# A change to a kernel

A Trainium2 kernel in raw Bass. Each change is traced through the code before it is run; then its result is given, and at the end why.

## The inputs

From the reference program:

~~~python
D_MODEL = 1024
BATCH = 1
SEQ = 256
DEPTH = 2
HEAD_DIM = 64
N_Q_HEADS = 8
N_KV_HEADS = 2
GQA_GROUP = N_Q_HEADS // N_KV_HEADS
ATTN_WIDTH = N_Q_HEADS * HEAD_DIM
KV_WIDTH = N_KV_HEADS * HEAD_DIM
QKV_COLS = ATTN_WIDTH + 2 * KV_WIDTH
CONV_WIDTH = D_MODEL - ATTN_WIDTH
IN_COLS = QKV_COLS + 3 * CONV_WIDTH
D_FF = 2752
BLOCK = 128
WINDOW = 128
N_BUCKETS = 32
MAX_DISTANCE = 128
GRID_W = 64
ROPE_THETA = 10000.0
SHORT_K = 3
HYENA_EMB = 33
HYENA_FILTER_WIDTH = 64
HYENA_MIN_DECAY = math.log(1e-2) / 0.3
HYENA_MAX_DECAY = math.log(1e-2) / 1.5
EPS = 1e-6
NEG_INF = -1e30
N_EVEN = (DEPTH + 1) // 2
N_ODD = DEPTH // 2
N_HEADS = D_MODEL // HEAD_DIM
A_HEADS = N_HEADS // 2
A_BRANCHES = ((128, 1), (512, 4), (2048, 16))
B_HEADS = N_HEADS - A_HEADS
B_Q_RANK = D_MODEL // 4
IDX_HEADS = 8
IDX_DIM = 32
TOPK_MAX = 256
C_HEADS = N_HEADS
C_KV_HEADS = C_HEADS // 8
C_WINDOW = 128
D_FF_2 = 2816
NUM_BUCKETS = 32
MAX_DISTANCE_2 = 2048
N_EVEN_2 = (DEPTH + 1) // 2
def setup_inputs(seed=0):
    out = dict(first_inputs(seed))
    for name, value in second_inputs(seed + 1).items():
        if name != "x":
            out[name + "_2"] = value
    return out
def setup_inputs(seed=0):
    import zlib
    import numpy as np
    out = dict(_drawn_inputs(seed))
    spreads = {}
    factors = {'rel_table': 2.869,
     'a_qk_g': 8.0,
     'a_sink': 8.0,
     'b_conv_b': 5.644,
     'c_qk_g': 8.0,
     'd_conv_b': 3.372,
     'd_f_b1': 3.349,
     'd_f_b2': 3.477,
     'd_f_b3': 3.146,
     'd_f_freq': 4.665,
     'final_g_2': 2.867,
     'hyb_cq_g_2': 4.24,
     'swa_sinks_2': 4.274}
    for name, (base, spread) in spreads.items():
        noise = np.random.default_rng([zlib.crc32(name.encode()), seed]).standard_normal(out[name].shape)
        drawn = base * np.exp(spread * noise) if base else spread * noise
        out[name] = __import__('jax').numpy.asarray(drawn.astype(out[name].dtype))
    for name, factor in factors.items():
        out[name] = (out[name] * factor).astype(out[name].dtype)
    return out
~~~

## The kernel

This version passes the check below. Parts that the changes do not touch are left out, as marked.

~~~python
import math
from contextlib import ExitStack
import numpy as np
import concourse.bass as bass
from concourse import mybir
F32 = mybir.dt.float32
BF16 = mybir.dt.bfloat16
ALU = mybir.AluOpType
ACT = mybir.ActivationFunctionType
AX = mybir.AxisListType
P = 128
D = 1024
KD = D // P
S = 256
TT = S // P
NFF = 22
# ... lines 17 to 28 left out
LAG = 2
NMOD = 18
# ... lines 31 to 50 left out
STAGES = [("ffn", 66), ("ab", 26), ("ffn", 66), ("ffn", 66), ("cd", 26), ("ffn", 66),
          ("ffn", 66), ("hy", 33), ("ffn", 66), ("ffn", 66), ("sw", 18), ("ffn", 66)]
FIRST = []
# ... lines 54 to 61 left out
        f, after = FIRST[i], FIRST[i] + -(-blocks // 3)
# ... lines 63 to 70 left out
ENTRY, STEPS, OWN, LEAVE = split_groups()
BEGIN = [(0, 0), (0, 1), (1, 0), (1, 1), (0, 2)]
SPLITS = list(BEGIN)
for _i, (_kind, _blocks) in enumerate(STAGES):
    SPLITS += ENTRY[_i]
    if _kind == "ffn":
        for _j in range(NFF):
            SPLITS += STEPS[_i, _j]
    else:
        SPLITS += OWN[_i] + LEAVE[_i]
SPLITS = [(t, b) for t, b in SPLITS if t < NT]
SPLIT_NO = {s: n + 1 for n, s in enumerate(SPLITS)}
DOWN_NO = {t: n for n, t in enumerate(sorted(t for t, b in SPLITS if b == 2))}
DOWN_TRIPLES = sorted(DOWN_NO)
def spread(first, last, slots):
# ... lines 86 to 93 stand in the diff
    "cd": dict(chunks=18, values={5}),
    "hy": dict(chunks=23, values={8, 9, 10, 11, 18, 19, 20, 21}),
    "sw": dict(chunks=10, values={9}),
}
PAIRS = {
    "hy": [(c, 4 + c, 8 + c, (2 * c, 2 * c + 1), None, c) for c in range(4)]
# ... lines 100 to 117 left out
def build(nc, stream, wmod, par, cst, cst0, xT, crow, out):
    scratch = nc.dram_tensor("bias_rows", (4, 16, 512), F32)
    with ExitStack() as ctx:
        def sb(name, shape, dt=F32):
            return ctx.enter_context(nc.sbuf_tensor(name, shape, dt))
        def sem(name):
            return ctx.enter_context(nc.semaphore(name))
# ... lines 125 to 131 left out
        ones = sb("ones", [P, P])
        x = sb("x", [P, KD, S])
        sq = sb("sq", [P, KD, S])
        proj = sb("proj", [P, 23, S])
        h_hi = sb("h_hi", [P, KD, S], BF16)
        h_lo = sb("h_lo", [P, KD, S], BF16)
        a_hi = sb("a_hi", [P, LAG + 1, S], BF16)
        a_lo = sb("a_lo", [P, LAG + 1, S], BF16)
# ... lines 140 to 145 left out
        modT = sb("modT", [P, NMOD, KD])
        ada = sb("ada", [P, 3, KD])
        rs = sb("rs", [P, S])
        gu = sb("gu", [P, 2, 2, S])
# ... lines 150 to 179 left out
        rope_c, rope_s = proj[:, 6:11, :], proj[:, 11:16, :]
        y_tmp = proj[:, 6:10, :].rearrange("p (b c) s -> p b (c s)", b=2)
        def backwards(c):
            return bass.AP(proj[:].tensor, proj[:, c, P - 1:P].offset, [[proj[:].ap[0][0], P], [P, TT], [-1, P]])
        def backwards_qb(c):
            return bass.AP(qb[:].tensor, qb[:, c, P - 1:P].offset, [[qb[:].ap[0][0], P], [P, TT], [-1, P]])
        oh_s = biasT[:].rearrange("p h c -> p (h c)")[:, 0:HOT]
        late_s = sq[:].rearrange("p k s -> p (k s)")[:, 0:CST0_W - HOT]
# ... lines 188 to 193 stand in the diff
        f_sq = f_taps.rearrange("p d t c -> p (d t) c")
        f_sum = qb[:].rearrange("p k s -> p (k s)").rearrange("p (t c) -> p t c", t=TT)
        f_dif = prob[:].rearrange("p b t s -> p (b t s)").rearrange("p (t c) -> p t c", t=TT)
        sig, act_in = gu[:, :, 0, :], gu[:, :, 1, :]
        norm_c = gu[:, 0].rearrange("p a s -> p (a s)")
        ucv = wide[:, 0:3072].rearrange("p (c s) -> p c s", s=S)
# ... lines 200 to 209 left out
        pw = [ctx.enter_context(nc.psum_tensor(f"pw{i}", [P, 512], F32)) for i in range(LAG + 1)]
        pssq = ctx.enter_context(nc.psum_tensor("pssq", [P, 512], F32))
# ... lines 212 to 214 left out
        def pa(name, i=0, w=1, rows=P):
            o, _ = PAR_AT[name]
            return par_s[0:rows, o + i:o + i + w]
# ... lines 218 to 225 left out
        land_load = [sem(f"land_load{i}") for i in range(LAND)]
        down_load = [sem(f"down_load{i}") for i in range(LAND)]
        hi_ready, lo_ready = sem("hi_ready"), sem("lo_ready")
        triple_used = sem("triple_used")
        mod_load = [sem(f"mod_load{i}") for i in range(MODR)]
        mod_used = sem("mod_used")
        cond_in = sem("cond_in")
        taps_out = sem("taps_out")
        sums_set = sem("sums_set")
        spectrum_ready = sem("spectrum_ready")
        decay_in = sem("decay_in")
        mod_done = sem("mod_done")
        par_in, rest_in, cst_in, cst0_in, x_in = sem("par_in"), sem("rest_in"), sem("cst_in"), sem("cst0_in"), sem("x_in")
        ones_set = sem("ones_set")
        cond_done = sem("cond_done")
        filt_mm, filt_dve, filt_act = sem("filt_mm"), sem("filt_dve"), sem("filt_act")
        rows_ready, rows_saved, bias_in = sem("rows_ready"), sem("rows_saved"), sem("bias_in")
        scaled, sum_ready, rsT_mm, rsT_ready = sem("scaled"), sem("sum_ready"), sem("rsT_mm"), sem("rsT_ready")
        sq_ready, ssq_ready = sem("sq_ready"), sem("ssq_ready")
        affine_ready, h_hi_ready, h_ready = sem("affine_ready"), sem("h_hi_ready"), sem("h_ready")
        gu_ready, silu_done, gated_ready = sem("gu_ready"), sem("silu_done"), sem("gated_ready")
        a_hi_ready, act_ready = sem("a_hi_ready"), sem("act_ready")
        x_updated, acc_done = sem("x_updated"), sem("acc_done")
        proj_mm, proj_evac = sem("proj_mm"), sem("proj_evac")
        mix_mm, mix_dve = sem("mix_mm"), sem("mix_dve")
        qk_ready, mask_ready = sem("qk_ready"), sem("mask_ready")
        dve_step = sem("dve_step")
        pair_s, pair_b, pair_e, pair_n = sem("pair_s"), sem("pair_b"), sem("pair_e"), sem("pair_n")
        pair_t, pair_c, pair_v = sem("pair_t"), sem("pair_c"), sem("pair_v")
        pair_oh, pair_o, conv_done = sem("pair_oh"), sem("pair_o"), sem("conv_done")
        conv_base, conv_evac, z_ready = sem("conv_base"), sem("conv_evac"), sem("z_ready")
        zt_mm, zt_copied, spec_mm, y_ready, inv_mm = sem("zt_mm"), sem("zt_copied"), sem("spec_mm"), sem("y_ready"), sem("inv_mm")
        rotg_set = sem("rotg_set")
        val_evac, qb_ready, no_sink_set = sem("val_evac"), sem("qb_ready"), sem("no_sink_set")
# ... lines 260 to 265 stand in the diff
        for i, (kind, _) in enumerate(STAGES):
            if kind == "ffn":
                ffn_no[i] = nf
                nf += 1
            else:
# ... lines 271 to 273 left out
        for i, (kind, _) in enumerate(STAGES):
# ... lines 275 to 277 left out
        NSTAGE = len(STAGES)
        kinds = [kind for kind, _ in STAGES]
        evac_no = {i: n - (12 if i > kinds.index("cd") else 0) - (8 if i > kinds.index("hy") else 0) for i, n in proj_no.items()}
        STAGE_OF = {kind: i for i, (kind, _) in enumerate(STAGES)}
        AFTER = [FIRST[i] + -(-blocks // 3) for i, (_, blocks) in enumerate(STAGES)]
        ROOT = {}
        for i, (kind, _) in enumerate(STAGES):
            ROOT["norm", i] = len(ROOT) + 1
            if kind == "cd":
                ROOT["filter"] = len(ROOT) + 1
            if kind in ("ab", "cd", "hy"):
                ROOT[kind] = len(ROOT) + 1
# ... lines 290 to 295 stand in the diff
            return (pw[0][:], pw[1][:])[HY_BANKED.index(n) % 2]
        def pair_bank(kind, g):
            return 1024 if kind == "cd" else 1024 + g % 2 * 512
        def seen(kind, tt):
            return P if kind in ("hy", "sw") and tt == 0 else S
        block = ctx.enter_context(nc.Block())
        @block.sync
        def _(sp):
# ... lines 304 to 336 left out
            for i, (kind, blocks) in enumerate(STAGES):
                mods = MOD_AT[i] if i in MOD_AT else []
                for n, t in enumerate(range(FIRST[i], AFTER[i])):
                    if n == 1 and i in MOD_AT and i and STAGES[i - 1][0] != "ffn":
                        sp.wait_ge(triple_used, FIRST[i])
# ... lines 342 to 352 left out
            for k in range(0, KD, 2):
                sp.wait_ge(affine_ready, KD * 6 + k + 2)
# ... lines 355 to 357 left out
        def _(pool):
# ... lines 359 to 361 left out
            g.memset(ones[:], 1.0).then_inc(ones_set, 1)
# ... lines 363 to 377 left out
        def _(pe):
            mm = nc.tensor.matmul
            def await_triple(t, blocks=3):
                pe.wait_ge(lo_ready, SPLIT_NO[t, blocks - 1])
            def product(o, lhs, rhs, start, stop):
                mm(o, lhs[0], rhs[0], start=start, stop=False, skip_group_check=True)
                mm(o, lhs[0], rhs[1], start=False, stop=False, skip_group_check=True)
                return mm(o, lhs[1], rhs[0], start=False, stop=stop, skip_group_check=True)
            def weights(t, b, i, j, n=P):
                return [r[:, t % RING, b, i * n + j.start:i * n + j.stop] for r in (ring_hi, ring_lo)]
            def hidden(k, j=slice(0, S)):
                return [h_hi[:, k, j], h_lo[:, k, j]]
            def filter_start():
                pe.wait_ge(rest_in, 16)
                pe.wait_ge(cst0_in, 16)
                for i, (tab, o, n) in enumerate((("tab1", 0, 8), ("tab2", 0, 8), ("tab2", 8, 8), ("tab2", 0, 16))):
                    mm(acc[0:n, i * 512:(i + 1) * 512], pa(tab, o, n, 33), oh_s[0:33, i * 512:(i + 1) * 512],
                       start=True, stop=True).then_inc(filt_mm, 1)
            def filter_layer(l):
                if l:
# ... lines 398 to 403 stand in the diff
                pe.wait_ge(filt_act, 3)
                if n:
                    pe.wait_ge(taps_out, n)
                mm(pssq[:], fh(2)[:, (n % 2) * P:(n % 2 + 1) * P], pa("fw4", (n // 2) * 512, 512, 64),
# ... lines 408 to 414 stand in the diff
                    for jt in range(TT):
                        for tt in range(TT):
                            m = mm(acc[:, (2 * c + jt) * 512:(2 * c + jt + 1) * 512],
# ... lines 418 to 424 stand in the diff
                for tt in range(TT):
                    m = mm(pssq[:, tt:tt + 1], rs[0:1, tt * P:(tt + 1) * P], ones[0:1, 0:1], start=(tt == 0), stop=True,
                           skip_group_check=True)
                m.then_inc(rsT_mm, 1)
            def sumsq(n):
                for k in range(KD):
                    pe.wait_ge(sq_ready, KD * n + k + 1)
                    m = mm(pssq[:, 0:S], ones[:], sq[:, k, :], start=(k == 0), stop=(k == KD - 1))
                m.then_inc(ssq_ready, 1)
            def ffn(i):
                f0, t0 = ffn_no[i] * NFF, FIRST[i]
                def up(j):
                    await_triple(t0 + j, 1)
                    if f0 + j > LAG:
                        pe.wait_ge(act_ready, f0 + j - LAG)
                    for b in range(2):
                        if b:
                            if j == 1 and deferred(i):
                                sumsq_of_sum(i)
                            await_triple(t0 + j, 2)
                        for k in range(KD):
                            if j == 0 and b == 0:
                                pe.wait_ge(h_ready, KD * i + k + 1)
# ... lines 448 to 462 stand in the diff
                        await_triple(t0 + j, 3)
                    m = product(accv[:, k, :], weights(t0 + j, 2, k, slice(0, P)),
                                [a_hi[:, j % (LAG + 1), :], a_lo[:, j % (LAG + 1), :]],
                                start=(j == 0 and k % 2 == 0), stop=(j == NFF - 1))
                    if k == KD - 1:
                        m.then_inc(triple_used, 1)
                    return m
                for j in range(NFF):
                    if i == 2 and j in LAYER_AT:
# ... lines 472 to 481 stand in the diff
                        down(j - LAG, k)
                for b in range(4):
                    for j in range(NFF - LAG, NFF):
                        for k in (2 * b, 2 * b + 1):
                            m = down(j, k)
# ... lines 487 to 494 left out
            def await_evac(n):
                if n in HY_VALUES:
                    pe.wait_ge(val_evac, HY_VALUES.index(n) + 1)
                else:
                    pe.wait_ge(proj_evac, evac_no[STAGE_OF["hy"]] + HY_OTHERS.index(n) + 1)
            def await_chunk(c):
                await_evac(CHUNKS["hy"].index(c))
            def chunk(i, kind, n):
                t, b = FIRST[i] + n // 3, n % 3
                bank = bank_of(kind, n)
                await_triple(t, b + 1)
# ... lines 506 to 516 left out
                if CHUNKS[kind][n] in MIXERS[kind]["values"]:
                    for tt in range(TT):
                        for k in range(KD):
                            m = product(bank[:, tt * P:(tt + 1) * P], hidden(k, slice(tt * P, (tt + 1) * P)),
                                        weights(t, b, k, slice(0, P)), start=(tt == 0 and k == 0), stop=(k == KD - 1))
                            if n and b == tt == k == 0:
                                m.then_inc(triple_used, 1)
                else:
                    for k in range(KD):
# ... lines 526 to 529 left out
                        if n and b == k == 0:
                            m.then_inc(triple_used, 1)
                m.then_inc(proj_mm, 1)
            def pair_scores(i, kind, p):
                qc, kc, vc, bias, _, oc = PAIRS[kind][p]
# ... lines 535 to 571 left out
            def pair_values(i, kind, p):
                qc, kc, vc, bias, _, oc = PAIRS[kind][p]
# ... lines 574 to 591 left out
            def out_products(i, j, ks, first=0, last=KD - 1):
                n = STAGES[i][1] - KD + j
                t, b = FIRST[i] + n // 3, n % 3
                await_triple(t, b + 1)
                for k in ks:
                    m = product(out_bank(j), weights(t, b, k, slice(0, P)), [o_hi[:, k, :], o_lo[:, k, :]],
                                start=(k == first and j % 2 == 0), stop=(k == last))
                    if first == 4 and k == 4 and j == 0:
                        m.then_inc(triple_used, 1)
# ... lines 601 to 792 left out
            def indexer(i):
                t, b = FIRST[i] + 7 // 3, 7 % 3
                await_triple(t, b + 1)
# ... lines 796 to 806 left out
            def queries_b(i):
                t, b = FIRST[i] + 8 // 3, 8 % 3
                await_triple(t, b + 1)
# ... lines 810 to 865 left out
                    out_part(i, "hy", p)
                    pair_values(i, "hy", p - 2)
                    if p < 9:
                        pair_turn(i, "hy", p - 1)
                merge_rest(i, "hy")
# ... lines 871 to 877 stand in the diff
                    continue
                if kind == "ab":
                    pe.wait_ge(cst_in, 16)
                    filter_start()
                    mixer_ab(i)
# ... lines 883 to 892 left out
        def _(act):
            fn = nc.scalar.activation
# ... lines 895 to 897 left out
            fn(condb[:], condb[:], ACT.Silu).then_inc(cond_done, 1)
            def bias_rows():
                act.wait_ge(rest_in, 16)
                for which, n in enumerate((8, 8, 8, 16)):
                    act.wait_ge(filt_mm, which + 1)
                    fn(f_rows[0:n, which, :], acc[0:n, which * 512:(which + 1) * 512], ACT.Copy, scale=8.0).then_inc(rows_ready, 1)
            def filter_layer(l):
                act.wait_ge(filt_dve, l + 1)
                fn(fh(l), ft(0), ACT.Sin).then_inc(filt_act, 1)
            def filter_squares():
                act.wait_ge(sums_set, 1)
                fn(f_sq, f_sq, ACT.Square).then_inc(filt_act, 1)
            def inverse_root(what, dst, src, scale):
                fn(dst, src, ACT.Ln, scale=scale, bias=eps_col[:, 0:1]).then_inc(ln_done, 1)
                act.wait_ge(ln_done, ROOT[what])
                fn(dst, dst, ACT.Exp, scale=-0.5).then_inc(root_ready, 1)
            def root_of(n):
                act.wait_ge(ssq_ready, n + 1)
                inverse_root(("norm", n), rs[:], pssq[:, 0:S], 1.0 / D)
            def root_table():
                nc.scalar.preload_act_table_set("natural_log_exp_and_others")
            def warm(func):
                fn(warmed[:], ones[0:1, 0:1], func)
            def squares(n):
                for k in range(KD):
                    act.wait_ge(x_updated if n else x_in, KD * (n - 1) + k + 1 if n else 16)
                    fn(sq[:, k, :], x[:, k, :], ACT.Square).then_inc(sq_ready, 1)
            def norm_deferred(n):
                kind = STAGES[n][0]
                root_table()
                for k in range(KD):
                    act.wait_ge(x_updated, KD * (n - 1) + k + 1)
                    fn(h_hi[:, k, :], x[:, k, :], ACT.Copy, scale=pa("ng2", (n - 6) * KD + k)).then_inc(h_hi_ready, 1)
                    if k % 2:
                        for q in (k - 1, k):
                            fn(sq[:, q, :], x[:, q, :], ACT.Square).then_inc(sq_ready, 1)
                split_high(ENTRY[n])
                if kind == "ffn":
                    split_high(STEPS[n, 0])
                if kind == "hy":
                    split_high(OWN[n][0:3])
# ... lines 939 to 947 stand in the diff
                    squares(n)
                    if n < NSTAGE:
                        split_high(ENTRY[n])
                    root_of(n)
                for k in range(KD if n < NSTAGE else 0):
                    act.wait_ge(affine_ready, KD * n + k + 1)
                    if n < 6:
                        ins = fn(h_hi[:, k, :], h[:, k, :], ACT.Identity, bias=modT[:, 3 * n, k:k + 1])
                    else:
                        ins = fn(h_hi[:, k, :], h[:, k, :], ACT.Copy)
                    ins.then_inc(h_hi_ready, 1)
# ... lines 959 to 961 left out
            def split_high(group):
                for t, b in group:
                    if t >= NT:
                        continue
                    assert SPLITS[high[0]] == (t, b), (SPLITS[high[0]], t, b)
                    high[0] += 1
                    if b < 2:
                        act.wait_ge(land_load[t % LAND], 16 * (t // LAND + 1))
                    else:
                        act.wait_ge(down_load[DOWN_NO[t] % LAND], 16 * (DOWN_NO[t] // LAND + 1))
                    if t >= RING:
                        old = max(i for i in range(NSTAGE) if FIRST[i] <= t - RING)
                        if kinds[old] == "ffn" and b < 2:
                            act.wait_ge(gu_ready, ffn_no[old] * NFF + t - RING - FIRST[old] + 1)
                        else:
                            act.wait_ge(triple_used, t - RING + 1)
                    fn(ring_hi[:, t % RING, b, :], land[:, t % LAND, b, :] if b < 2 else land_d[:, DOWN_NO[t] % LAND, :],
                       ACT.Copy).then_inc(hi_ready, 1)
# ... lines 980 to 986 stand in the diff
                    act.wait_ge(gu_ready, f * NFF + j + 1)
                    fn(sig[:, j % 2, :], pw[j % (LAG + 1)][:, 0:S], ACT.Silu).then_inc(silu_done, 1)
                act.wait_ge(gated_ready, f * NFF + j + 1)
                fn(a_hi[:, j % (LAG + 1), :], act_in[:, j % 2, :], ACT.Copy).then_inc(a_hi_ready, 1)
                if j or not deferred(i):
                    split_high(STEPS[i, j])
            squares(0)
            root_table()
            root_of(0)
            split_high(BEGIN[0:2])
            def pair_exp(i, kind, p):
                sinks, g = PAIRS[kind][p][4], pair_no[i] + p
                act.wait_ge(pair_b, g + 1)
                if kind == "cd":
                    act.wait_ge(pair_t, g - 1)
                    for a in range(2):
                        for tt in range(TT):
                            q = 2 * a + tt
                            ins = fn(pb_cd[g % 2][:, a, tt, :], (pw[2], pssq)[a][:, tt * S:(tt + 1) * S], ACT.Exp, scale=SCALE,
                                     bias=nb[:, g % 2, q:q + 1], accum_out=dn[:, g % 2, q:q + 1])
# ... lines 1007 to 1024 left out
            def pair_out(i, kind, p):
# ... lines 1026 to 1028 left out
                fn(o_hi[:, oc, :], acc[:, o:o + S], ACT.Copy).then_inc(pair_oh, 1)
# ... lines 1030 to 1044 left out
            def mixer_ab(i):
                t = FIRST[i] + 2
                def evac(n):
                    act.wait_ge(proj_mm, proj_no[i] + n + 1)
                    fn(proj[:, CHUNKS["ab"][n], :], pw[n % 2][:, 0:S], ACT.Copy).then_inc(proj_evac, 1)
# ... lines 1050 to 1084 left out
            def mixer_cd(i):
                t = FIRST[i] + 2
                def evac(n):
                    act.wait_ge(proj_mm, proj_no[i] + n + 1)
                    fn(proj[:, CHUNKS["cd"][n], :], pw[n % 2][:, 0:S], ACT.Copy).then_inc(proj_evac, 1)
                def base(n):
                    c = CHUNKS["cd"][n] - 6
                    act.wait_ge(proj_mm, proj_no[i] + n + 1)
                    fn(ucv[:, c, :], pw[n % 2][:, 0:S], ACT.Identity, scale=pa("dcw", 12 + c), bias=pa("dcb", c)).then_inc(conv_base, 1)
                def copy_z(h):
                    act.wait_ge(zt_mm, h + 1)
                    fn(ztok[:, :, h * S:(h + 1) * S], acc[:, 1536:2048].rearrange("p (t c) -> p t c", t=TT), ACT.Copy).then_inc(zt_copied, 1)
                act.wait_ge(filt_mm, 12)
# ... lines 1098 to 1143 left out
            def mixer_hy(i):
# ... lines 1145 to 1151 left out
                def relu_of(r):
# ... lines 1153 to 1156 left out
                    fn(relu[:, r % 2, :, 0:w], acc[:].rearrange("p (b s) -> p b s", b=4)[:, :, 0:w], ACT.Relu).then_inc(relu_done, 1)
# ... lines 1158 to 1248 left out
        def _(dve):
            v = nc.vector
            steps = [0]
            def done(ins):
                steps[0] += 1
                ins.then_inc(dve_step, 1)
                dve.wait_ge(dve_step, steps[0])
# ... lines 1256 to 1258 left out
            def filter_layer(l):
                dve.wait_ge(filt_mm, 5 + l)
# ... lines 1261 to 1266 left out
            def filter_tap(n):
                dve.wait_ge(filt_mm, 8 + n)
                v.tensor_tensor(f_taps[:, n // 2, n % 2, :], pssq[:], c0("decay", (n % 2) * 512, 512), ALU.mult).then_inc(taps_out, 1)
            def filter_sums():
                dve.wait_ge(taps_out, 4)
                done(v.memset(f_taps[0:1, 1, 0, :], 0.0))
                v.tensor_tensor(f_sum, f_taps[:, 0], f_taps[:, 1], ALU.add)
                v.tensor_tensor(f_dif, f_taps[:, 1], f_taps[:, 0], ALU.subtract).then_inc(sums_set, 1)
# ... lines 1275 to 1281 stand in the diff
                for jt in range(TT):
                    v.tensor_tensor(KR[:, jt, :], acc[:, jt * 512:(jt + 1) * 512], norm_c, ALU.mult)
                    ins = v.tensor_tensor(KI[:, jt, :], acc[:, (2 + jt) * 512:(3 + jt) * 512], norm_c, ALU.mult)
                ins.then_inc(spectrum_ready, 1)
            def mod_block(g, k):
                dve.wait_ge(mod_load[k % MODR], g * (16 * KD // MODR) + 16 * (k // MODR + 1))
                if k == 0 and g >= 2:
                    dve.wait_ge(mod_done, g - 1)
                v.scalar_tensor_tensor(modw[:, k % MODR, :], modw[:, k % MODR, :], 1.0, condb[:], ALU.mult, ALU.mult,
                                       accum_out=macc[:, g % 2, k:k + 1]).then_inc(mod_used, 1)
                if k == KD - 1:
                    o = PAR_AT["bmod"][0]
                    dve.wait_ge(mod_used, g * KD + KD)
                    v.tensor_tensor(modT[:, g, :], macc[:, g % 2, :], par_s[:, o + g * KD:o + (g + 1) * KD],
                                    ALU.add).then_inc(mod_done, 1)
# ... lines 1297 to 1299 left out
            def low_half(n, k):
                dve.wait_ge(h_hi_ready, KD * n + k + 1)
                v.scalar_tensor_tensor(h_lo[:, k, :], x[:, k, :], pa("ng2", (n - 6) * KD + k), h_hi[:, k, :],
                                       ALU.mult, ALU.subtract).then_inc(h_ready, 1)
            def norm_deferred(n):
                kind = STAGES[n][0]
                dve.wait_ge(sq_ready, KD * n + KD)
                done(v.tensor_tensor(sq[:, 0:4, :], sq[:, 0:4, :], sq[:, 4:8, :], ALU.add))
                done(v.tensor_tensor(sq[:, 0:2, :], sq[:, 0:2, :], sq[:, 2:4, :], ALU.add))
                v.tensor_tensor(sq[:, 0, :], sq[:, 0, :], sq[:, 1, :], ALU.add).then_inc(sum_ready, 1)
                split_low(ENTRY[n])
                if kind == "ffn":
                    split_low(STEPS[n, 0])
# ... lines 1313 to 1321 stand in the diff
                    done(v.scalar_tensor_tensor(ada[:, 0, :], modT[:, 3 * n + 1, :], 1.0, pa("ng1", n * KD, KD), ALU.add, ALU.mult))
                if n == 0:
                    dve.wait_ge(x_in, 16)
                    split_low(BEGIN[0:2])
# ... lines 1326 to 1331 stand in the diff
                        v.scalar_tensor_tensor(h[:, k, :], x[:, k, :], g, rs[:], ALU.mult, ALU.mult).then_inc(affine_ready, 1)
                    if k >= 2 and n < NSTAGE:
                        c = k - 2
                        dve.wait_ge(h_hi_ready, KD * n + c + 1)
                        if n < 6:
                            ins = v.scalar_tensor_tensor(h_lo[:, c, :], h[:, c, :], modT[:, 3 * n, c:c + 1], h_hi[:, c, :],
                                                         ALU.add, ALU.subtract)
# ... lines 1339 to 1346 stand in the diff
                    if t >= NT:
                        continue
                    assert SPLITS[low[0]] == (t, b), (SPLITS[low[0]], t, b)
                    low[0] += 1
                    dve.wait_ge(hi_ready, SPLIT_NO[t, b])
                    v.tensor_tensor(ring_lo[:, t % RING, b, :], land[:, t % LAND, b, :] if b < 2 else land_d[:, DOWN_NO[t] % LAND, :],
                                    ring_hi[:, t % RING, b, :], ALU.subtract).then_inc(lo_ready, 1)
            def own_low(i, t, blocks=range(3)):
                split_low([(t, b) for b in blocks if (t, b) in OWN[i]])
            def residual(i):
# ... lines 1357 to 1362 stand in the diff
                    elif k == KD - 2:
                        dve.wait_ge(triple_used, AFTER[i])
                    if i >= 6:
                        if k % 2 == 0:
                            src = accv[:, k:k + 2, :]
                            if kinds[i] in PART:
                                src = pw[k // 2][:].rearrange("p (c s) -> p c s", s=S) if k < 4 else accv[:, k - 4:k - 2, :]
                            v.scalar_tensor_tensor(x[:, k:k + 2, :], src, 1.0 if i % 3 == 1 else 0.5, x[:, k:k + 2, :],
                                                   ALU.mult, ALU.add).then_inc(x_updated, 2)
                            if k >= 2 and deferred(i + 1):
                                low_half(i + 1, k - 2)
                                low_half(i + 1, k - 1)
                        continue
                    gate = ada[:, 2, k:k + 1]
                    src = accv[:, k, :]
# ... lines 1378 to 1392 stand in the diff
                                        rs[:].unsqueeze(1).to_broadcast([P, 2, S]), ALU.mult).then_inc(scaled, 1)
                    dve.wait_ge(silu_done, f0 + j + 1)
                    if t0 + j > LAG:
                        dve.wait_ge(triple_used, t0 + j - LAG)
                    up_half = act_in[:, j % 2, :] if deferred(i) else pw[j % (LAG + 1)][:, S:2 * S]
                    v.tensor_tensor(act_in[:, j % 2, :], sig[:, j % 2, :], up_half, ALU.mult).then_inc(gated_ready, 1)
                    dve.wait_ge(a_hi_ready, f0 + j + 1)
                    v.tensor_tensor(a_lo[:, j % (LAG + 1), :], act_in[:, j % 2, :], a_hi[:, j % (LAG + 1), :], ALU.subtract).then_inc(act_ready, 1)
# ... lines 1401 to 1416 left out
            def head_norms(i):
                dve.wait_ge(proj_evac, proj_no[i] + 5)
                v.tensor_tensor(sqh[:, 0:5, :], proj[:, 0:5, :], proj[:, 0:5, :], ALU.mult).then_inc(mix_dve, 1)
                r = sqh[:, 0:5, :]
                own_low(i, FIRST[i] + 3)
                dve.wait_ge(root_ready, ROOT["ab"])
# ... lines 1423 to 1426 left out
            def pair_bias(i, kind, p):
                bias, sinks, g = PAIRS[kind][p][3], PAIRS[kind][p][4], pair_no[i] + p
# ... lines 1429 to 1459 left out
            def pair_out(i, kind, p):
# ... lines 1461 to 1463 left out
                v.tensor_tensor(o_lo[:, oc, :], acc[:, o:o + S], o_hi[:, oc, :], ALU.subtract).then_inc(pair_o, 1)
            def mixer_sw(i):
                t, n0 = FIRST[i] + 2, proj_no[i]
                def evac(n):
# ... lines 1468 to 1474 left out
                    elif n == 0:
                        ins = v.tensor_tensor(proj[:, c, :], bank[:, 0:S], rs[:], ALU.mult)
                    else:
                        ins = v.tensor_tensor(backwards(c), bank[:, 0:S].rearrange("p (t s) -> p t s", t=TT),
# ... lines 1479 to 1486 left out
                v.tensor_copy(rsT[:], pssq[:, 0:TT]).then_inc(rsT_ready, 1)
# ... lines 1488 to 1503 left out
            def mixer_cd(i):
# ... lines 1505 to 1514 left out
                def filtered(jt):
# ... lines 1516 to 1522 left out
                    ins = v.tensor_tensor(YN[:, jt, :], YN[:, jt, :], y_tmp[:, 1, :], ALU.subtract)
# ... lines 1524 to 1599 left out
            def mixer_hy(i):
                t = FIRST[i]
                def evac(n):
                    c = CHUNKS["hy"][n]
                    dve.wait_ge(proj_mm, proj_no[i] + (n if n < 7 else n - 2) + 1)
                    if c < 4:
                        ins = v.tensor_tensor(backwards(c), hy_bank(n)[:, 0:S].rearrange("p (t s) -> p t s", t=TT),
                                              rs[:].rearrange("p (t s) -> p t s", t=TT), ALU.mult)
                    else:
                        ins = v.tensor_tensor(proj[:, c, :], hy_bank(n)[:, 0:S], rs[:], ALU.mult)
                    ins.then_inc(proj_evac, 1)
                def gather(r):
# ... lines 1612 to 1615 left out
                    for b in range(4):
                        ins = v.scalar_tensor_tensor(msk[:, tt, 0:w], relu[:, r % 2, b, 0:w], widx[:, tt, 4 * hc + b:4 * hc + b + 1],
# ... lines 1618 to 1646 left out
                for k in range(2):
                    ins = v.scalar_tensor_tensor(sqh[:, k, :], proj[:, 12 + k, :], pa("hcq", k), cqr[:], ALU.mult, ALU.mult)
# ... lines 1649 to 1946 left out
~~~

## The check

Each version is built for the chip and then run in the instruction-level simulator with its race detector on. The run must end, and the outputs must be finite and agree with the reference within bounds. A version can fail by a data race, a semaphore race, a deadlock, NaN or inf, wrong values, a read of memory that it has not written, or a refusal by the build. The simulator fills memory that was never written with NaN and refuses most reads of bytes that still belong to an earlier tile. The race detector takes semaphore waits and drains, with what follows from them, as order. Queue order serves between TensorE's matmuls and transposes, except in the row-tile case below; on another engine it does not order a compute instruction's write after an earlier compute instruction's read, whatever the distance. It also counts as data races, when nothing orders them, two engines on one PSUM bank and 32-partition quadrant, reads included; two matmuls from different row tiles of one tiling mode into one bank and quadrant; and two Pool instructions in which different Q7 cores both read or both write the same 16 partitions, the cores being counted from each operand's start partition. A wait on an engine's compute instruction covers its earlier compute instructions. Most reads of SBUF or PSUM bytes last written under another tensor's name are refused, padding included.

## Change 1, to the kernel above

~~~diff
--- before.py
+++ after.py
@@ -86,8 +86,9 @@
     blocks = [(g, k) for g in range(first, last) for k in range(KD)]
     cut = [len(blocks) * s // slots for s in range(slots + 1)]
     return [blocks[cut[s]:cut[s + 1]] for s in range(slots)]
-MOD_AT = {0: [[]] + spread(2, 8, 20) + [[]], 2: [[]] + spread(8, 12, 18) + [[]] * 3,
-          3: [[]] + spread(12, 17, 18) + [[]] * 3, 5: [[]] + spread(17, 18, 20) + [[]]}
+MOD_AT = {0: [[]] + spread(2, 8, 20) + [[]], 2: [[]] * 3 + spread(8, 12, 17) + [[]] * 2,
+          3: [[]] * 3 + spread(12, 17, 17) + [[]] * 2, 5: [[]] * 3 + spread(17, 18, 18) + [[]]}
+RAW = (2, 3, 5)
 LAYER_AT, TAP_AT = (3, 6, 9), (12, 13, 14, 15)
 MIXERS = {
     "ab": dict(chunks=18, values={5}),
@@ -188,6 +189,9 @@
         wide = biasT[:].rearrange("p h c -> p (h c)")
         zc = qb
         neg_sink = sb("neg_sink", [P, 24])
+        raw_hi, raw_lo = (proj[:, c:c + 4, :].rearrange("p c s -> p (c s)").bitcast(BF16).rearrange("p (k s) -> p k s", s=S) for c in (8, 12))
+        shift = sb("shift", [P, 2, KD], BF16)
+        bsb = sb("bsb", [P, 4])
         spare = proj[:].rearrange("p c s -> p (c s)")
         f_rows = wide[0:16, HOT:2 * HOT].rearrange("h (s j) -> h s j", s=4)
         f_taps = spare[:, 2816:4864].rearrange("p (d t c) -> p d t c", d=2, t=TT)
@@ -260,6 +264,8 @@
         cq_sq, cq_mm, cq_ready, idx_mm = sem("cq_sq"), sem("cq_mm"), sem("cq_ready"), sem("idx_mm")
         qidx_ready, wqb_mm, relu_done, relu_used, idx_scores = sem("qidx_ready"), sem("wqb_mm"), sem("relu_done"), sem("relu_used"), sem("idx_scores")
         root_ready, ln_done = sem("root_ready"), sem("ln_done")
+        raw_hi_ready, raw_ready, shift_ready = sem("raw_hi_ready"), sem("raw_ready"), sem("shift_ready")
+        bias_mm, bias_out, raw_scaled = sem("bias_mm"), sem("bias_out"), sem("raw_scaled")
         out_saved = sem("out_saved")
         ffn_no, proj_no = {}, {}
         nf = np_ = 0
@@ -290,6 +296,7 @@
         ROOT["norm", NSTAGE] = len(ROOT) + 1
         def deferred(n):
             return 6 <= n < NSTAGE
+        SUM_NO = {n: m + 1 for m, n in enumerate([n for n in range(NSTAGE) if n in RAW or 6 <= n])}
         def hy_bank(n):
             if n < 6:
                 return (pw[0][:], pw[1][:], acc[:, 0:512], acc[:, 512:1024], acc[:, 1024:1536], acc[:, 1536:2048])[n]
@@ -398,6 +405,7 @@
                     pe.wait_ge(filt_act, l)
                 else:
                     pe.wait_ge(decay_in, 16)
+                    pe.wait_ge(bias_out, 2)
                 mm(pssq[0:64, 0:S], pa(("fw1", "fw2", "fw3")[l], 0, 64, 64 if l else 33), fh(l - 1) if l else c0("zT", rows=33),
                    start=True, stop=True).then_inc(filt_mm, 1)
             def filter_tap(n):
@@ -408,7 +416,7 @@
                    start=True, stop=True).then_inc(filt_mm, 1)
             def filter_spectrum():
                 pe.wait_ge(sums_set, 2)
-                mm(pw[2][:], ones[:], f_sq[:, 0, :], start=True, stop=True).then_inc(filt_mm, 1)
+                mm(pw[2][:], ones[:], f_sq[:, 3, :], start=True, stop=True).then_inc(filt_mm, 1)
                 spectrum(f_sum, f_dif).then_inc(filt_mm, 1)
             def spectrum(a, b):
                 for c, src in enumerate((a, b)):
@@ -418,7 +426,9 @@
                                    cs("CS"[c], tt * 256 + jt * P, P), src[:, tt, :], start=(tt == 0), stop=(tt == TT - 1))
                 return m
             def sumsq_of_sum(n):
-                pe.wait_ge(sum_ready, n - 5)
+                pe.wait_ge(sum_ready, SUM_NO[n])
+                if n in RAW:
+                    pe.wait_ge(bias_out, 2 * RAW.index(n) + 1)
                 mm(pssq[:, 0:S], ones[:], sq[:, 0, :], start=True, stop=True).then_inc(ssq_ready, 1)
             def turn_root(n):
                 pe.wait_ge(root_ready, ROOT["norm", n])
@@ -448,15 +458,38 @@
                             m = product(pw[j % (LAG + 1)][:, b * S:(b + 1) * S], weights(t0 + j, b, k, slice(0, P)), hidden(k),
                                         start=(b == 0 and k == 0), stop=(k == KD - 1))
                     m.then_inc(gu_ready, 1)
-                def up_first():
+                def up_first(j=0):
                     for k in range(KD):
                         pe.wait_ge(h_ready, KD * i + k + 1)
                         for b in range(2):
                             if k == 0:
-                                await_triple(t0, b + 1)
-                            m = product(pw[0][:, b * S:(b + 1) * S], weights(t0, b, k, slice(0, P)), hidden(k),
+                                await_triple(t0 + j, b + 1)
+                            m = product(pw[j][:, b * S:(b + 1) * S], weights(t0 + j, b, k, slice(0, P)), hidden(k),
                                         start=(b == 0 and k == 0), stop=(k == KD - 1))
                     m.then_inc(gu_ready, 1)
+                def up_raw(j):
+                    for k in range(KD):
+                        pe.wait_ge(raw_ready, KD * RAW.index(i) + k + 1)
+                        if j == 0 and k == KD - 1:
+                            sumsq_of_sum(i)
+                        for b in range(2):
+                            if k == 0:
+                                await_triple(t0 + j, b + 1)
+                            m = product(pw[j][:, b * S:(b + 1) * S], weights(t0 + j, b, k, slice(0, P)), [raw_hi[:, k, :], raw_lo[:, k, :]],
+                                        start=(b == 0 and k == 0), stop=(k == KD - 1))
+                    m.then_inc(gu_ready, 1)
+                def shift_products(j):
+                    if j == 0:
+                        pe.wait_ge(shift_ready, RAW.index(i) + 1)
+                    else:
+                        pe.wait_ge(root_ready, ROOT["norm", i])
+                    for b in range(2):
+                        await_triple(t0 + j, b + 1)
+                        for k in range(KD):
+                            o = S + 2 * j + b
+                            m = product(pssq[:, o:o + 1], weights(t0 + j, b, k, slice(0, P)), [shift[:, 0, k:k + 1], shift[:, 1, k:k + 1]],
+                                        start=(b == 0 and k == 0), stop=(k == KD - 1))
+                    m.then_inc(bias_mm, 1)
                 def down(j, k):
                     if k == 0:
                         pe.wait_ge(act_ready, f0 + j + 1)
@@ -472,10 +505,17 @@
                         filter_layer(LAYER_AT.index(j))
                     if i == 2 and j in TAP_AT:
                         filter_tap(TAP_AT.index(j))
-                    if j == 0:
+                    if j < 2 and i in RAW:
+                        if j == 0:
+                            shift_products(0)
+                        pe.wait_ge(act_ready, f0)
+                        up_raw(j)
+                        if j == 1:
+                            shift_products(1)
+                    elif j == (2 if i in RAW else 0):
                         if f0:
                             pe.wait_ge(act_ready, f0)
-                        up_first()
+                        up_first(j)
                     else:
                         up(j)
                     for k in range(KD if j >= LAG else 0):
@@ -871,7 +911,7 @@
             pe.wait_ge(ones_set, 1)
             sumsq(0)
             for i, (kind, blocks) in enumerate(STAGES):
-                if i and not deferred(i):
+                if i and not deferred(i) and i not in RAW:
                     sumsq(i)
                 if kind == "ffn":
                     ffn(i)
@@ -939,9 +979,26 @@
                 root_of(n)
                 if kind == "ffn":
                     warm(ACT.Silu)
+            def norm_raw(n):
+                root_table()
+                for k in range(KD):
+                    act.wait_ge(x_updated, KD * (n - 1) + k + 1)
+                    fn(raw_hi[:, k, :], x[:, k, :], ACT.Copy, scale=ada[:, 0, k:k + 1]).then_inc(raw_hi_ready, 1)
+                    if k % 2:
+                        for q in (k - 1, k):
+                            fn(sq[:, q, :], x[:, q, :], ACT.Square).then_inc(sq_ready, 1)
+                split_high(ENTRY[n])
+                root_of(n)
+                warm(ACT.Silu)
+                for k in range(KD):
+                    act.wait_ge(affine_ready, KD * n + k + 1)
+                    fn(h_hi[:, k, :], h[:, k, :], ACT.Identity, bias=modT[:, 3 * n, k:k + 1]).then_inc(h_hi_ready, 1)
             def norm(n):
                 if deferred(n):
                     norm_deferred(n)
+                    return
+                if n in RAW:
+                    norm_raw(n)
                     return
                 if n:
                     root_table()
@@ -980,7 +1037,11 @@
             def own_high(i, t, blocks=range(3)):
                 split_high([(t, b) for b in blocks if (t, b) in OWN[i]])
             def silu(f, j):
-                if deferred(i):
+                if i in RAW and j < 2:
+                    act.wait_ge(raw_scaled, 2 * RAW.index(i) + j + 1)
+                    act.wait_ge(bias_out, 2 * RAW.index(i) + j + 1)
+                    fn(sig[:, j % 2, :], sig[:, j % 2, :], ACT.Silu, bias=bsb[:, 2 * j:2 * j + 1]).then_inc(silu_done, 1)
+                elif deferred(i):
                     act.wait_ge(scaled, (f - 4) * NFF + j + 1)
                     fn(sig[:, j % 2, :], sig[:, j % 2, :], ACT.Silu).then_inc(silu_done, 1)
                 else:
@@ -1275,7 +1336,7 @@
             def filter_squares():
                 dve.wait_ge(filt_act, 4)
                 done(v.tensor_tensor(f_sq[:, 0:2, :], f_sq[:, 0:2, :], f_sq[:, 2:4, :], ALU.add))
-                v.tensor_tensor(f_sq[:, 0, :], f_sq[:, 0, :], f_sq[:, 1, :], ALU.add).then_inc(sums_set, 1)
+                v.tensor_tensor(f_sq[:, 3, :], f_sq[:, 0, :], f_sq[:, 1, :], ALU.add).then_inc(sums_set, 1)
             def filter_spectrum():
                 dve.wait_ge(root_ready, ROOT["filter"])
                 dve.wait_ge(filt_mm, 13)
@@ -1313,9 +1374,34 @@
                 if kind == "hy":
                     split_low(OWN[n][0:3])
                 dve.wait_ge(root_ready, ROOT["norm", n])
+            def raw_low(n, k):
+                dve.wait_ge(raw_hi_ready, KD * RAW.index(n) + k + 1)
+                v.scalar_tensor_tensor(raw_lo[:, k, :], x[:, k, :], ada[:, 0, k:k + 1], raw_hi[:, k, :],
+                                       ALU.mult, ALU.subtract).then_inc(raw_ready, 1)
+            def shift_out(n, j):
+                dve.wait_ge(bias_mm, 2 * RAW.index(n) + j + 1)
+                v.tensor_copy(bsb[:, 2 * j:2 * j + 2], pssq[:, S + 2 * j:S + 2 * j + 2]).then_inc(bias_out, 1)
+                dve.wait_ge(bias_out, 2 * RAW.index(n) + j + 1)
+            def norm_raw(n):
+                shift_out(n, 0)
+                dve.wait_ge(sq_ready, KD * n + KD)
+                done(v.tensor_tensor(sq[:, 0:4, :], sq[:, 0:4, :], sq[:, 4:8, :], ALU.add))
+                done(v.tensor_tensor(sq[:, 0:2, :], sq[:, 0:2, :], sq[:, 2:4, :], ALU.add))
+                v.tensor_tensor(sq[:, 0, :], sq[:, 0, :], sq[:, 1, :], ALU.add).then_inc(sum_ready, 1)
+                split_low(ENTRY[n])
+                dve.wait_ge(root_ready, ROOT["norm", n])
+                hidden_of(n)
+            def scale_shift(n):
+                dve.wait_ge(mod_done, 3 * n + 2)
+                done(v.scalar_tensor_tensor(ada[:, 0, :], modT[:, 3 * n + 1, :], 1.0, pa("ng1", n * KD, KD), ALU.add, ALU.mult))
+                done(v.tensor_copy(shift[:, 0, :], modT[:, 3 * n, :]))
+                v.tensor_tensor(shift[:, 1, :], modT[:, 3 * n, :], shift[:, 0, :], ALU.subtract).then_inc(shift_ready, 1)
             def norm(n):
                 if deferred(n):
                     norm_deferred(n)
+                    return
+                if n in RAW:
+                    norm_raw(n)
                     return
                 if n < 6:
                     dve.wait_ge(mod_done, 3 * n + 2)
@@ -1326,6 +1412,10 @@
                 if 0 < n < NSTAGE:
                     split_low(ENTRY[n][0:1])
                 dve.wait_ge(root_ready, ROOT["norm", n])
+                hidden_of(n)
+                if 0 < n < NSTAGE:
+                    split_low(ENTRY[n][1:])
+            def hidden_of(n):
                 for k in range(KD + 2):
                     if k < KD:
                         g = ada[:, 0, k:k + 1] if n < 6 else pa("ng2", (n - 6) * KD + k) if n < NSTAGE else pa("fg", k)
@@ -1339,8 +1429,6 @@
                         else:
                             ins = v.tensor_tensor(h_lo[:, c, :], h[:, c, :], h_hi[:, c, :], ALU.subtract)
                         ins.then_inc(h_ready, 1)
-                if 0 < n < NSTAGE:
-                    split_low(ENTRY[n][1:])
             low = [0]
             def split_low(group):
                 for t, b in group:
@@ -1357,6 +1445,8 @@
                 if i < 6:
                     dve.wait_ge(mod_done, 3 * i + 3)
                     done(v.tensor_scalar(ada[:, 2, :], modT[:, 3 * i + 2, :], 1.0 if i % 3 == 1 else 0.5, None, ALU.mult))
+                if i + 1 in RAW:
+                    scale_shift(i + 1)
                 for k in range(KD):
                     if k % 2 == 0 and k < KD - 2:
                         dve.wait_ge(acc_done, 3 * i + k // 2 + 1)
@@ -1378,15 +1468,37 @@
                     if kinds[i] in PART:
                         src = pw[k // 2][:, k % 2 * S:(k % 2 + 1) * S] if k < 4 else accv[:, k - 4, :]
                     v.scalar_tensor_tensor(x[:, k, :], src, gate, x[:, k, :], ALU.mult, ALU.add).then_inc(x_updated, 1)
-                    if k >= 3 and k % 2 and deferred(i + 1):
-                        low_half(i + 1, k - 3)
-                        low_half(i + 1, k - 2)
+                    if k >= 3 and k % 2 and (deferred(i + 1) or i + 1 in RAW):
+                        for q in (k - 3, k - 2):
+                            if i + 1 in RAW:
+                                raw_low(i + 1, q)
+                            else:
+                                low_half(i + 1, q)
+                if i + 1 in RAW:
+                    raw_low(i + 1, KD - 2)
+                    raw_low(i + 1, KD - 1)
                 if deferred(i + 1):
                     low_half(i + 1, KD - 2)
                     low_half(i + 1, KD - 1)
             def ffn(i):
                 f0, t0 = ffn_no[i] * NFF, FIRST[i]
+                def gated_raw(j):
+                    dve.wait_ge(gu_ready, f0 + j + 1)
+                    v.tensor_tensor(gu[:, j], pw[j][:].rearrange("p (b s) -> p b s", b=2),
+                                    rs[:].unsqueeze(1).to_broadcast([P, 2, S]), ALU.mult).then_inc(raw_scaled, 1)
+                    if j:
+                        shift_out(i, j)
+                    dve.wait_ge(silu_done, f0 + j + 1)
+                    dve.wait_ge(triple_used, t0 + j - LAG)
+                    v.scalar_tensor_tensor(act_in[:, j, :], act_in[:, j, :], bsb[:, 2 * j + 1:2 * j + 2], sig[:, j, :],
+                                           ALU.add, ALU.mult).then_inc(gated_ready, 1)
+                    dve.wait_ge(a_hi_ready, f0 + j + 1)
+                    v.tensor_tensor(a_lo[:, j, :], act_in[:, j, :], a_hi[:, j, :], ALU.subtract).then_inc(act_ready, 1)
+                    split_low(STEPS[i, j])
                 def gated(j):
+                    if i in RAW and j < 2:
+                        gated_raw(j)
+                        return
                     if deferred(i):
                         dve.wait_ge(gu_ready, f0 + j + 1)
                         v.tensor_tensor(gu[:, j % 2], pw[j % (LAG + 1)][:].rearrange("p (b s) -> p b s", b=2),
~~~

### Trace

1. Hunks in order.
- `MOD_AT` is re-spread over the slots of stages 2, 3 and 5; `RAW = (2, 3, 5)` is new.
- `raw_hi` and `raw_lo` are bf16 views of `proj` chunks 8-11 and 12-15; `shift` and `bsb` are small new tensors.
- Six semaphores are added, and `SUM_NO` replaces `n - 5`.
- `filter_layer(0)` also waits `bias_out` 2, and the filter norm moves from `f_sq[:, 0]` to `f_sq[:, 3]`.
- PE: `up_first(j)`, `up_raw`, `shift_products` (`pssq` columns 256-259), `sumsq_of_sum` for RAW stages.
- ACT: `norm_raw`, and a Silu with bias.
- DVE: `raw_low`, `shift_out`, `norm_raw`, `scale_shift`, `hidden_of`, `gated_raw`, and additions in `residual`.

2. `MOD_AT` lengths: 3+17+2 = 22, the same for stage 3, and 3+18+1 = 22. `gated_raw` runs no mod blocks, and slots 0-2 are empty. `scale_shift(2)` waits `mod_done` 8, and stage 0 makes groups up to 7, so 8 is reached. `scale_shift(3)` needs 11, and stage 2 reaches 12. `scale_shift(5)` needs 17, and stage 3 reaches 17. The gate of stage 5 needs 18, made in stage 5. Closed.

3. `raw_hi`: 4 chunks x 256 fp32 = 2048 bf16 = 8 x 256, floats 2048:3072 of `proj`; `raw_lo` is 3072:4096. `f_taps` is 2816:4864, so the two overlap. Does stage 2 suffer? Raw is read by PE at j = 0 and 1, and the taps are written at j = 12-15 after `filt_mm` waits on later PE work. Does stage 3 suffer? Its raw writes start after `x_updated` of `residual(2)`. `f_sq[:, 3]` is 4352:4864, above 4096, so the final sum survives. The first three quarters must be consumed before `residual(2)`. The call sites of `filter_sums` and `filter_squares` are left out; moving only the surviving operand to index 3 is consistent with the squares ending in stage 2 and the spectrum coming later. `f_sum` is in `qb` and `f_dif` in `prob`, outside the raw views.

4. Is the in-place change of `filter_squares` ordered? The first add reads `f_sq[:, 2:4]` and is closed by `done`. The second then writes `f_sq[:, 3]`, with reads from 0 and 1. PE reads index 3 after `sums_set` 2. Closed.

5. The rope tables also lie in `proj` 6-15, but serve stage 4. For stage 5, ACT writes `raw_hi` only after `x_updated` of `residual(4)`, and that wait covers earlier DVE instructions. `raw_low` waits `raw_hi_ready`, which chains back to DVE itself.

6. `scale_shift(i+1)` rewrites `ada[:, 0]` inside `residual(i)`. Old readers are DVE's `raw_low` and affine instructions, whose completion is implied by `h_hi_ready`, and ACT's raw copies, waited by `raw_hi_ready`. `shift` is re-written after DVE waited `bias_mm` for both earlier products. The intermediate results have `done`. ACT's scale read follows an `x_updated` wait, later on DVE. Closed.

7. Counts in `residual`: k = 3 gives raw 0,1; k = 5 gives 2,3; k = 7 gives 4,5; the tail gives 6,7. `raw_ready` rises 8 per RAW stage, matching `KD * RAW.index(i) + k + 1`. `x_updated` rises by one per k for i < 6. ACT needs only `x_updated` for k = 0, already issued, so no cycle arises there.

8. PSUM `pw[0]` and `pw[1]`: after a PART mixer the residual reads them for k < 4. PE's first `up_raw(0)` product waits `raw_ready` 1, which follows the x updates of k = 0..3 on DVE, so both banks are read out. After an ffn, `act_ready` f0 covers the previous readers. `up_first(2)` uses `pw[2]` after `act_ready` f0, the same value that `up(2)` would wait for. At j = 3 `up` waits `act_ready` f0+1, after `gated_raw(0)`.

9. PSUM `pssq`. `shift_products(0)` waits `shift_ready`, a DVE instruction after the previous stage's pssq reads on DVE. It opens at column 256 with start, writes column 257 with clear bits, and both groups finish before another start. `sumsq_of_sum` waits `bias_out` 2r+1, so DVE's copy is over; its start clears bits, not data. `shift_products(1)` waits `root_ready`, so ACT's Ln read of the bank is over. The PSUM page of the Trainium skill makes any two engines on one bank and quadrant a collision, reads included; these waits keep them apart. At stage 2, j = 3, `filter_layer(0)` overwrites the bank after `bias_out` 2, which is exactly `shift_out(2, 1)`. Closed.

10. Cycle search. PE: products(0), raw(0) to k = 6, sumsq, rest, raw(1), products(1). DVE: `shift_out(0)`, sum, `split_low(ENTRY)`, root, `hidden_of`, `gated_raw(0)`. ACT: raw copies, squares, `split_high(ENTRY)`, root, `h_hi`. PE reaches sumsq from `raw_ready`, `bias_out` and `sum_ready`, none of which needs the root. `SUM_NO` gives 1, 2, 3 for stages 2, 3, 5 and 4 for stage 6, matching the order of `sum_ready`.

11. One open dependency: `shift_products(0)` awaits blocks (t0, 0) and (t0, 1), while DVE sits in `shift_out(n, 0)` before `split_low(ENTRY[n])`. Would ENTRY hold those blocks? If so, PE and DVE wait on each other. `split_groups` is left out. The printed `BEGIN` runs two triples ahead in blocks 0 and 1 before stage 0. The old `norm` put `ENTRY[n][1:]` behind all of the hidden work, though PE wanted (t0, 0) and (t0, 1) with the first hidden chunk. LEAVE groups exist for mixers. These point to the first triple being split before entry, without proving it.

12. `up_raw(1)` awaits (t0+1, 0..1). If these are in ENTRY they come after the sum, before the root, and PE's sumsq is already issued by then. `STEPS[i, 0]` is split in `gated_raw(0)` on DVE and in the unchanged ACT branch, since `deferred(i)` is false. The order of `SPLITS` is kept: ENTRY, then STEPS.

13. `gated_raw`: `gu[:, j]` takes both halves times `rs`. ACT applies Silu with `bsb[:, 2j]` after `raw_scaled` and `bias_out`. DVE computes (act_in + bsb[2j+1]) * sig. Since h = x*g*rs + shift, W.h = rs*(W.xg) + W.shift, so the algebra agrees. `act_in` is read by DVE after `silu_done`, which follows `raw_scaled`. After an ffn stage, ACT's prior `gu` reads are closed by `a_hi_ready` and `silu_done`. `rs` is not rewritten before the next root.

14. `sq`: the squares come after `x_updated`, so DVE reads of `late_s` are over. The DMA that refills it has its wait left out; `ssq_ready` still follows every read of `sq` in the stage. `hidden_of` writes `h` after the root, and `h_hi`/`h_lo` of the previous stage are no longer read by then. The allocation of `h` is left out.

15. Operands: `pssq` is the sole PSUM input of the copy, matmul inputs are bf16 pairs, the [P, 1] scalars are fp32, and growth is about 48 bytes per partition. Legal.

16. Weighing. No printed line gives a fault. The riskiest new access is the `pssq` bank shared by PE, ACT and DVE, closed by `bias_out` before sumsq and `root_ready` before `shift_products(1)`. The remaining doubts are the content of `ENTRY` (a deadlock) and the place of the filter squares (wrong values). The forecast is a pass.

Verdict before the run: it passes the check (chance of passing: 75 in 100).

### Result

The version passed the check. It also gave the right result on a Trainium2 chip.

## Why change 1 passed

A near version produced NaN or inf:

~~~text
NonfiniteError: dt.float32@pw2_set:[[512, 128], [1, 512]]_acted has 34048 nan elements, 51.953125%
~~~

From that version to this one:

~~~diff
--- before.py
+++ after.py
@@ -417,5 +417,5 @@
             def filter_spectrum():
                 pe.wait_ge(sums_set, 2)
-                mm(pw[2][:], ones[:], f_sq[:, 0, :], start=True, stop=True).then_inc(filt_mm, 1)
+                mm(pw[2][:], ones[:], f_sq[:, 3, :], start=True, stop=True).then_inc(filt_mm, 1)
                 spectrum(f_sum, f_dif).then_inc(filt_mm, 1)
             def spectrum(a, b):
@@ -1337,5 +1337,5 @@
                 dve.wait_ge(filt_act, 4)
                 done(v.tensor_tensor(f_sq[:, 0:2, :], f_sq[:, 0:2, :], f_sq[:, 2:4, :], ALU.add))
-                v.tensor_tensor(f_sq[:, 0, :], f_sq[:, 0, :], f_sq[:, 1, :], ALU.add).then_inc(sums_set, 1)
+                v.tensor_tensor(f_sq[:, 3, :], f_sq[:, 0, :], f_sq[:, 1, :], ALU.add).then_inc(sums_set, 1)
             def filter_spectrum():
                 dve.wait_ge(root_ready, ROOT["filter"])
~~~

The riskiest place is the shared memory in `proj`. `raw_hi` and `raw_lo` cover floats 2048:3072 and 3072:4096. `f_taps` covers 2816:4864, so `f_sq[:, 0]` is 2816:3328, wholly inside the raw halves, and `f_sq[:, 3]` is 4352:4864, outside them.

The sum of squares must live until the cd stage: the norm matmul is the twelfth `filt_mm` increment (4 + 3 + 4 + 1), and `mixer_cd` on ACT waits `act.wait_ge(filt_mm, 12)`. Before that, `norm_raw(3)` and `raw_low` write the raw halves for stage 3. The line that keeps it right is `v.tensor_tensor(f_sq[:, 3, :], f_sq[:, 0, :], f_sq[:, 1, :], ALU.add)`, with the matmul reading index 3.

The near version differs only in that index. Its message names `pw2_set` of 128 x 512, `_acted`: 34048 of 65536 elements, or 266 columns times 128 partitions. The `ones` matmul gives each column the same sum on all partitions. Likely, bf16 pairs read as fp32 gave sums of either sign, and `Ln` made NaN of the negative ones; a sum of squares would not be negative. The message does not name the overwriting instruction. The overlap comes from the code, not from a skill page.

The trace in hindsight. The forecast was right. Step 3 decided it: it found the overlap of 2048:4096 with 2816:4864 and that index 3, at 4352:4864, survives. That is the fault the near version shows. It rested partly on left-out calls, saying the squares end in stage 2; the pass supports that for this order.

Step 7 is false in "ACT needs only `x_updated` for k = 0": the loop waits `KD * (n - 1) + k + 1` for every k. `raw_low` on q up to 5 inside the loop runs after the update of q, so there is still no cycle.

Steps 11 and 12 guessed at `ENTRY`, and step 14 at the refill of `late_s` and the allocation of `h`; the run ended with right values, which settles the deadlock doubt for these groups.

To carry over. When a change lays a new buffer over a scratch area, compare the float ranges with every value that must outlive the first new write, up to its last reader in a later stage.
